# A change to a kernel

A Trainium2 kernel in Tile. Each change is traced through the code before it is run; then its result is given, and at the end why.

## The inputs

From the reference program:

~~~python
D_MODEL = 1024
BATCH = 1
SEQ = 256
DEPTH = 2
GRID_W = 64
CTX_LEN = 256
RET_HEADS = 4
RET_DK = 128
RET_DV = 128
RET_CHUNK = 128
NA_HEADS = 8
NA_DH = 64
NA_WIN_R = 8
NA_WIN_C = 16
NA_QB = NA_WIN_C
NA_KBW = 2 * NA_WIN_C
POOL_SIZES = (2, 4, 8, 16)
POOL_GROUP = D_MODEL // len(POOL_SIZES)
MOE_GROUPS = 4
MOE_PER_GROUP = 8
MOE_EXPERTS = MOE_GROUPS * MOE_PER_GROUP
MOE_HIDDEN = D_MODEL // 2
MOE_TOPK = 2
ROPE_BASE = 10000.0
LN_EPS = 1e-5
N_MOD = 6
DEEPNORM_ALPHA = (2 * DEPTH) ** 0.25
DEEPNORM_BETA = (8 * DEPTH) ** -0.25
RET_QKW = RET_HEADS * RET_DK
RET_VW = RET_HEADS * RET_DV
NA_W = NA_HEADS * NA_DH
MIX_W = RET_VW + NA_W
OFF_RK = 0
OFF_RV = OFF_RK + RET_QKW
OFF_NK = OFF_RV + RET_VW
OFF_NV = OFF_NK + NA_W
KV_COLS = OFF_NV + NA_W
OFF_RQ = KV_COLS
OFF_RG = OFF_RQ + RET_QKW
OFF_NQ = OFF_RG + RET_VW
IN_COLS = OFF_NQ + NA_W
kernel_name = 'hybrid_retention_natten_pool_hmoe_dit'
_drawn_inputs = setup_inputs
def setup_inputs(seed: int = 0) -> dict:
    key = jax.random.key(seed)
    ks = jax.random.split(key, 21)
    f32 = jnp.float32
    def nrm(k, shape, scale):
        return jax.random.normal(k, shape, f32) * scale
    n_ab = (DEPTH + 1) // 2
    n_pool = DEPTH // 2
    base_log_decay = -(5.0 + jnp.arange(RET_HEADS, dtype=f32)) * jnp.log(2.0)
    return {
        'x': nrm(ks[0], (BATCH, SEQ, D_MODEL), 1.0),
        'c': nrm(ks[1], (BATCH, D_MODEL), 1.0),
        'ctx': nrm(ks[2], (BATCH, CTX_LEN, D_MODEL), 1.0),
        'c_ctx': nrm(ks[3], (D_MODEL,), 1.0),
        'w_mod': nrm(ks[4], (DEPTH, D_MODEL, N_MOD * D_MODEL), 0.5 * D_MODEL ** -0.5),
        'b_mod': nrm(ks[5], (DEPTH, N_MOD * D_MODEL), 0.02),
        'ln_g': 1.0 + nrm(ks[6], (DEPTH, 2, D_MODEL), 0.02),
        'ln_b': nrm(ks[7], (DEPTH, 2, D_MODEL), 0.02),
        'ab_w_in': nrm(ks[8], (n_ab, D_MODEL, IN_COLS), D_MODEL ** -0.5),
        'ab_w_out': nrm(ks[9], (n_ab, MIX_W, D_MODEL), DEEPNORM_BETA * MIX_W ** -0.5),
        'ab_log_decay': base_log_decay + nrm(ks[10], (n_ab, 2, RET_HEADS), 0.05),
        'ab_rpb': nrm(ks[11], (n_ab, NA_HEADS, 2 * NA_WIN_R - 1, 2 * NA_WIN_C - 1), 0.1),
        'pool_w': nrm(ks[12], (n_pool, len(POOL_SIZES), POOL_GROUP, POOL_GROUP), DEEPNORM_BETA * POOL_GROUP ** -0.5),
        'pool_scale': 1.0 + nrm(ks[13], (n_pool, D_MODEL), 0.1),
        'moe_w_r1': nrm(ks[14], (DEPTH, D_MODEL, MOE_GROUPS), D_MODEL ** -0.5),
        'moe_b_r1': nrm(ks[15], (DEPTH, MOE_GROUPS), 0.01),
        'moe_w_r2': nrm(ks[16], (DEPTH, MOE_GROUPS, D_MODEL, MOE_PER_GROUP), D_MODEL ** -0.5),
        'moe_b_r2': nrm(ks[17], (DEPTH, MOE_GROUPS, MOE_PER_GROUP), 0.01),
        'moe_w_gate': nrm(ks[18], (DEPTH, MOE_EXPERTS, D_MODEL, MOE_HIDDEN), D_MODEL ** -0.5),
        'moe_w_up': nrm(ks[19], (DEPTH, MOE_EXPERTS, D_MODEL, MOE_HIDDEN), D_MODEL ** -0.5),
        'moe_w_down': nrm(ks[20], (DEPTH, MOE_EXPERTS, MOE_HIDDEN, D_MODEL), DEEPNORM_BETA * MOE_HIDDEN ** -0.5),
    }
def setup_inputs(seed=0):
    import zlib
    import numpy as np
    out = dict(_drawn_inputs(seed))
    spreads = {}
    factors = {'ctx': 2.889,
     'b_mod': 4.933,
     'ab_log_decay': 24.008,
     'ab_rpb': 64.0,
     'pool_scale': 5.708,
     'moe_b_r1': 200.0,
     'moe_b_r2': 47.877}
    for name, (base, spread) in spreads.items():
        noise = np.random.default_rng([zlib.crc32(name.encode()), seed]).standard_normal(out[name].shape)
        drawn = base * np.exp(spread * noise) if base else spread * noise
        out[name] = jnp.asarray(drawn.astype(out[name].dtype))
    for name, factor in factors.items():
        out[name] = (out[name] * factor).astype(out[name].dtype)
    return out
~~~

## The kernel

This version passes the check below. Parts that the changes do not touch are left out, as marked.

~~~python
import math
from contextlib import ExitStack
import numpy as np
import concourse.bass as bass
import concourse.tile as tile
from concourse import mybir
from concourse._compat import with_exitstack
F32 = mybir.dt.float32
I32 = mybir.dt.int32
F32R = mybir.dt.float32r
AF = mybir.ActivationFunctionType
ALU = mybir.AluOpType
AX = mybir.AxisListType
PSUM = bass.MemoryType.PSUM
P = 128
SEQ = 256
D = 1024
NJ = 8
GRID_W = 64
HR = 4
# ... lines 21 to 27 left out
NB = 136
# ... lines 29 to 42 left out
    for tt in range(2):
# ... lines 44 to 80 left out
def kern(ctx: ExitStack, tc: tile.TileContext, x, c, cx, c_ctx, w_mod, b_mod, ln, w_in, w_out,
         log_decay, bias, pool_w, pool_scale, wr, br, w_gate, w_up, w_down, consts, band, out):
    nc = tc.nc
    V, S, G, T = nc.vector, nc.scalar, nc.gpsimd, nc.tensor
    keep = ctx.enter_context(tc.tile_pool(name="keep", bufs=1))
# ... lines 86 to 89 left out
    kc = keep.tile([P, C_END], F32, name="kc")
    h = keep.tile([P, 2, D], F32, name="h")
    tp = keep.tile([P, 2, NJ, P], F32, name="tp")
    one1 = keep.tile([P, 1], F32, name="one1")
    ones = one1.to_broadcast([P, P])
    scc = keep.tile([P, 2, NJ], F32, name="scc")
    rows = keep.tile([P, D], F32, name="rows")
    zb = keep.tile([P, 2], mybir.dt.bfloat16, name="zb")
    bm = keep.tile([96, P], F32, name="bm")
    mods = dpool.tile([2, 6 * D], F32, name="mods")
    fus = dpool.tile([4, 2, D], F32, name="fus")
    ident = kc[:, C_ID:C_ID + P]
# ... lines 102 to 105 left out
    def bc():
        return ring.tile([P, D], F32, tag="bc", name="bc")
    nrow = [0]
    def row_load(src):
        n = src.shape[0]
        r = -(-nrow[0] // n) * n % 4
        nrow[0] = r + n
        G.dma_start(out=rows.rearrange("(g r) n -> g r n", r=32)[r:r + n, 0, :], in_=src)
        return range(r, r + n)
    def row_cast(rs):
        ts = []
        for r in rs:
            t = bc()
            G.partition_broadcast(t, rows[32 * r:32 * r + 1, :], channels=P)
            ts.append(t)
        return ts
    def bvec(src):
        return row_cast(row_load(src))
# ... lines 124 to 133 stand in the diff
            nc.sync.dma_start(out=w[0].rearrange("p (j n) -> p j n", j=NJ), in_=src)
        else:
            for k in range(2):
                nc.sync.dma_start(out=w[k].rearrange("p (j n) -> p j n", j=4), in_=src[:, 4 * k:4 * k + 4])
    def mod_piece(pp, w, L, m, half, col=None, cs=None, summed=False):
        lo = m * D + half * 512
        wj = w if summed else [v[:, 512 * j:512 * j + 512] for v in w for j in range(NJ // len(w))]
        r = 4 * (12 * L + 2 * m + half)
        pm = pp.tile([P, 512], F32, tag="ps", name="pm")
        for g in range(4):
            T.matmul(pm[32 * g:32 * g + 32, 0:P], ident[0:96, r + g:r + g + 1].to_broadcast([96, 32]), bm, start=True, stop=False)
        for j in range(len(wj)):
            cj = ones[:, 0:32] if summed else scc[:, 0, j:j + 1].to_broadcast([P, 32]) if col is None else cs[:, j, :]
            for g in range(4):
                T.matmul(pm[32 * g:32 * g + 32, 0:P], cj, wj[j][:, g * P:g * P + P], start=False, stop=j == len(wj) - 1)
# ... lines 149 to 153 left out
        if col is not None:
            pt = pp.tile([P, 512], F32, tag="ps", name="pt")
            T.transpose(pt[:, 0:P], mr, ident)
            V.tensor_copy(col[:, :, 4 * half:4 * half + 4], pt[:, 0:P].rearrange("p (g s r) -> p s g r", g=4, s=2)[:, :, :, 0])
        else:
            G.dma_start(out=mods[L, lo:lo + 512].rearrange("(g n) -> g n", g=4), in_=mr.rearrange("(g r) n -> g r n", r=32)[:, 0, :])
    def fuse(f, i, L, which, m):
        f = f[0:8, 0:512].rearrange("p (k n) -> p k n", k=4)
        G.dma_start(out=f[:, 0:2, :], in_=ln[L, which].rearrange("k (a b) -> a k b", a=8))
        G.dma_start(out=f[:, 2:4, :], in_=mods[L if which == 0 else L + 1, m * D:(m + 2) * D].rearrange("(k a b) -> a k b", k=2, a=8))
        G.tensor_mul(f[:, 0, :], f[:, 0, :], f[:, 3, :])
        G.tensor_mul(f[:, 1, :], f[:, 1, :], f[:, 3, :])
        G.tensor_add(f[:, 1, :], f[:, 1, :], f[:, 2, :])
        G.dma_start(out=fus[i].rearrange("k (a b) -> a k b", a=8), in_=f[:, 0:2, :])
    def layer_norm(z, g, b, dst, xn=True, done=None, rest=None):
        def as_z(ap, z):
            return ap.rearrange("p (a n) -> p a n", a=2) if len(z.shape) == 3 else ap
        st = keep.tile([P, 2, 2, 6], F32, tag="lnst", name="lnst")
        mv = keep.tile([P, 2, 2], F32, tag="lnmv", name="lnmv")
        rs = keep.tile([P, 2, 2], F32, tag="lnrs", name="lnrs")
        for tt in range(2):
            zs = [z(tt, hf) for hf in range(2)]
            for hf in range(2):
                V.bn_stats(out=st[:, tt, hf, :], in_=zs[hf])
            V.bn_aggr(out=mv[:, tt, :], in_=st[:, tt, :, :].rearrange("p a b -> p (a b)"))
            r0, r1 = rs[:, tt, 0:1], rs[:, tt, 1:2]
            V.tensor_scalar(out=r0, in0=mv[:, tt, 1:2], scalar1=EPS, scalar2=None, op0=ALU.add)
            V.reciprocal(r0, r0)
            S.activation(r0, r0, AF.Sqrt)
            for hf in range(2):
                sl = slice(hf * 512, hf * 512 + 512)
                o, cut = dst(tt, hf)
                z_ = zs[hf]
                if len(z_.shape) == 3:
                    V.scalar_tensor_tensor(out=as_z(o, z_), in0=z_, scalar=mv[:, tt, 0:1], in1=as_z(g[:, sl], z_), op0=ALU.subtract, op1=ALU.mult)
                else:
                    V.scalar_tensor_tensor(out=o, in0=cut(z_), scalar=mv[:, tt, 0:1], in1=cut(g[:, sl]), op0=ALU.subtract, op1=ALU.mult)
            if rest:
                rest(tt, r0)
            for hf in range(0 if rest else 2):
                sl = slice(hf * 512, hf * 512 + 512)
# ... lines 195 to 205 stand in the diff
            zh, yv = h[:, tt, sl], y[tt, hf]
            if gate is not None:
                V.tensor_mul(yv, yv, gate[:, sl])
            if len(yv.shape) == 3:
                z3 = zh.rearrange("p (a n) -> p a n", a=2)
                V.scalar_tensor_tensor(out=z3, in0=z3, scalar=ALPHA, in1=yv, op0=ALU.mult, op1=ALU.add)
            else:
# ... lines 213 to 224 stand in the diff
        return tp[:, tt, 4 * hf:4 * hf + 4, :].rearrange("p j a -> p (j a)"), lambda v: v
    def flat_h(tt, hf):
        return h[:, tt, hf * 512:hf * 512 + 512], lambda v: v
    wgf = w_gate.rearrange("l e d h -> (l e) d h")
    wuf = w_up.rearrange("l e d h -> (l e) d h")
    wdf = w_down.rearrange("l e d h -> (l e) d h")
    slots = {}
    nslot = [0]
    def slot_at(k):
        if k not in slots:
            slots[k] = big_tile("slot")
        return slots[k]
    def slot():
        nslot[0] += 1
        return slot_at((nslot[0] - 1) % NSLOT)
    def expert_parts(eid, cond=None):
        kw = {} if cond is None else {"cond": cond}
        views = []
        def gu(hf):
            wv = slot().rearrange("p (m j n) -> p m j n", m=2, j=4)
            for m, src in ((0, wgf), (1, wuf)):
                s = src[bass.ds(eid, 1)].rearrange("o (p j) n -> p (o j) n", j=NJ)[:, 4 * hf:4 * hf + 4, :]
# ... lines 247 to 258 left out
    with ExitStack() as ax:
        at = ax.enter_context(tc.tile_pool(name="att", bufs=1))
        wk = ax.enter_context(tc.tile_pool(name="attw", bufs=2))
        pp = ax.enter_context(tc.tile_pool(name="attps", bufs=8, space=PSUM))
        def ps():
            return pp.tile([P, 512], F32, tag="ps", name="ps")
        hhi, hlo = [big_tile(f"h{i}", F32R).rearrange("p (j n) -> p j n", j=NJ) for i in range(2)]
# ... lines 266 to 277 left out
        cs = bq[:, 2048:2304].rearrange("p (j r) -> p j r", j=NJ)
        hraw = [t.rearrange("p (j n) -> p j n", j=NJ) for t in (bv_[:, 0:2048], bk[:, 2048:4096])]
        yT = tp.rearrange("p t j a -> p (t j a)").rearrange("p (j n) -> p j n", j=NJ)
        dd = tp.rearrange("p t j a -> p (t j a)").rearrange("p (k t n) -> p k t n", k=4, t=2)
        cc = at.tile([P, 2, NJ], F32, name="cc")
        nc.sync.dma_start(out=cc[:, 0, :], in_=c[0].rearrange("(p j) -> p j", j=NJ))
        nc.sync.dma_start(out=cc[:, 1, :], in_=c_ctx.rearrange("(p j) -> p j", j=NJ))
        ld = at.tile([P, 8], F32, name="ld")
        S.dma_start(out=ld, in_=log_decay[0].rearrange("a b -> (a b)").unsqueeze(0).partition_broadcast(P))
        S.dma_start(out=bm, in_=b_mod.rearrange("l (a b) -> (l a) b", b=P))
        V.memset(one1, 1.0)
        V.memset(zb, 0.0)
        side = []
        def pump(n):
            for _ in range(n):
                if side:
                    side.pop(0)()
        def split(raw, k):
            for i in range(2):
                sl = slice(1024 * i, 1024 * i + 1024)
                S.copy(whi[:, k, sl], raw[:, sl])
                V.tensor_sub(wlo[:, k, sl], raw[:, sl], whi[:, k, sl].bitcast(F32))
# ... lines 300 to 315 left out
        def turn(src, dst, lo, scale):
            def fin():
                pt = ps()
                for hh in range(HR):
                    T.transpose(pt[:, hh * P:hh * P + P], src[:, hh, :], ident)
                S.mul(dst[:, :, lo:lo + P], pt.rearrange("p (h n) -> p h n", h=HR), scale)
            side.append(fin)
        def rope(p, tt, dst, scale):
            p = p.rearrange("p (h d) -> p h d", h=HR)
            co = kc[:, C_COS + 64 * tt:C_COS + 64 * tt + 64].unsqueeze(1).to_broadcast([P, HR, 64])
            si = kc[:, C_SIN + 64 * tt:C_SIN + 64 * tt + 64].unsqueeze(1).to_broadcast([P, HR, 64])
# ... lines 327 to 334 left out
            G.tensor_sub(o[:, :, 0:64], o[:, :, 0:64], a)
            G.tensor_add(o[:, :, 64:128], o[:, :, 64:128], b)
            turn(o, dst, tt * P, scale)
        def rk_out(i, p):
            if i < 2:
                rope(p, i, rkT, 1.0)
            else:
                rt = bc()[:, 0:512]
                S.copy(rt, p)
                turn(rt.rearrange("p (h d) -> p h d", h=HR), rkT, i * P, 1.0)
        rg = tp[:, 0].rearrange("p j a -> p (j a)").rearrange("p (t n) -> p t n", t=2)
        blocks = [
            (0, [tok(t) for t in range(4)], rk_out, (0, 0, 0, 0), (0, 0, 1, 1)),
            (4, [tok(t) for t in range(2)], lambda i, p: rope(p, i, rqT, RET_SCALE), (0, 0), (1, 1)),
            (2, [feat(f, 512) for f in range(4)], lambda i, p: S.copy(nkT[:, i, :], p), (1, 1, 0, 0), (0, 0, 0, 0)),
            (6, [feat(f, 256) for f in range(4)], lambda i, p: S.mul(nqT[:, i, :], p[:, 0:256], 0.125), (0, 0, 0, 0), (0, 0, 0, 0)),
            (3, [tok(t) for t in range(4)], lambda i, p: S.copy(nv[:, i, :], p), (1, 1, 1, 1), (0, 1, 0, 1)),
            (1, [tok(t) for t in range(4)], lambda i, p: S.copy(rv[:, i, :], p), (1, 1, 1, 1), (1, 1, 1, 1)),
            (5, [tok(t) for t in range(2)], lambda i, p: S.activation(rg[:, i, :], p, AF.Silu), (1, 1), (1, 1)),
        ]
        soft, bxs = {}, {}
        def na_scores(f, qt):
            if qt == 0:
                bxs[f] = wk.tile([P, 16, GRID_W], F32, tag="bx", name="bx")
                G.dma_start(out=bxs[f], in_=bias[:, f])
            pr = [ps(), ps()]
            for e in range(2):
                T.matmul(pr[e], nqT[64 * e:64 * e + 64, f, qt * P:qt * P + P], nkT[64 * e:64 * e + 64, f, :], start=True, stop=True)
            for e in range(2):
                s = wk.tile([P, 512], F32, tag="nas", name="nas", bufs=4)
                mx = wk.tile([P, 4], F32, tag="namx", name="namx", bufs=4)
                bf = bxs[f].rearrange("p a b -> p (a b)")
                o = (6 * e + 2 - 2 * qt) * GRID_W
                step = 12 * GRID_W - o
                bv = bf[:, o:o + 256].unsqueeze(1).to_broadcast([P, 2, 256])
                ap_ = [list(a_) for a_ in bv.ap]
                ap_[1][0] = step
# ... lines 372 to 374 left out
                S.activation(s, s, AF.Exp, scale=-1.0, bias=mx[:, 0:1], accum_out=mx[:, 1:2])
                V.reciprocal(mx[:, 2:3], mx[:, 1:2])
                S.mul(s, s, mx[:, 2:3])
                soft[f, qt, e] = s
        def na_trans(f, qt):
            for e in range(2):
                s = soft.pop((f, qt, e))
                pt = ps()
                for k in range(4):
                    T.transpose(pt[:, k * P:k * P + P], s[:, k * P:k * P + P], ident)
                S.copy(pTt[e][:, :, qt * P:qt * P + P], pt.rearrange("p (k n) -> p k n", k=4))
        def na_out(f):
            po = ps()
# ... lines 388 to 406 left out
        def ret_scores(hh):
            for a in range(2):
                p = ps()
# ... lines 410 to 413 left out
        def ret_out(hh):
            if not rpo:
                rpo.extend([ps(), ps()])
# ... lines 417 to 420 left out
        st = at.tile([P, 2, HR, 6], F32, name="st")
        mv = at.tile([P, 2, HR, 2], F32, name="mv")
        rs = at.tile([P, 2, HR], F32, name="rs")
        def ret_norm(tt):
            for hh in range(HR):
                V.bn_stats(out=st[:, tt, hh, :], in_=rpo[tt][:, hh * P:hh * P + P])
                V.bn_aggr(out=mv[:, tt, hh, :], in_=st[:, tt, hh, :])
            V.tensor_scalar(out=rs[:, tt, :], in0=mv[:, tt, :, 1], scalar1=EPS, scalar2=None, op0=ALU.add)
            V.reciprocal(rs[:, tt, :], rs[:, tt, :])
            S.activation(rs[:, tt, :], rs[:, tt, :], AF.Sqrt)
            for hh in range(HR):
                sl = slice(hh * P, hh * P + P)
                V.scalar_tensor_tensor(out=rg[:, tt, sl], in0=rpo[tt][:, sl], scalar=mv[:, tt, hh, 0:1], in1=rg[:, tt, sl],
                                       op0=ALU.subtract, op1=ALU.mult)
                V.tensor_scalar(out=rg[:, tt, sl], in0=rg[:, tt, sl], scalar1=rs[:, tt, hh:hh + 1], scalar2=None, op0=ALU.mult)
        def ret_trans():
            pts = []
            for tt in range(2):
                pts.append(ps())
                for hh in range(HR):
                    T.transpose(pts[tt][:, hh * P:hh * P + P], rg[:, tt, hh * P:hh * P + P], ident)
            for tt in range(2):
                pt = pts[tt].rearrange("p (h n) -> p h n", h=HR)
                S.copy(yy[0][:, 0, 0:4, tt * P:tt * P + P], pt)
                V.tensor_sub(yy[0][:, 1, 0:4, tt * P:tt * P + P], pt, yy[0][:, 0, 0:4, tt * P:tt * P + P].bitcast(F32))
        shs = at.tile([P, 2, 2, NJ], F32, name="shs")
        WO = (2, 3, 0, 1)
        steps = [(0, 0), (1, 0), (0, 1), (1, 1)] + [(n, k) for n in range(2, len(blocks)) for k in range(2)]
        items = [("m", 0, 1, 0), ("m", 0, 0, 0), ("w", 0, 0), ("w", 4, 0), ("m", 0, 1, 1), ("m", 0, 0, 1)]
        mq = [("m", 0, m, hf) for m in range(2, 6) for hf in range(2)] + [("m", 1, m, hf) for m in (0, 1, 2, 5, 3) for hf in range(2)]
        for t in range(2, len(steps)):
            nm = (0, 0, 0, 0, 1, 1, 1, 2, 2, 2, 2, 2, 2, 1)[t]
            items += [("w", blocks[steps[t][0]][0], steps[t][1])] + mq[:nm]
# ... lines 454 to 481 left out
        def take(kind, use):
            it, us = ready.pop(0)
# ... lines 484 to 488 left out
        def mod_sum(us, L, m, hf):
            t1 = wk.tile([P, 512], F32, tag="ms1", name="ms", bufs=MSB)
            for j in range(8):
                w, cj = us[j // 4][:, 512 * (j % 4):512 * (j % 4) + 512], scc[:, 0, j:j + 1]
                if j == 0:
                    V.tensor_scalar(out=t1, in0=w, scalar1=cj, scalar2=None, op0=ALU.mult)
                else:
                    V.scalar_tensor_tensor(out=t1, in0=w, scalar=cj, in1=t1, op0=ALU.mult, op1=ALU.add)
            rs_ = [t1]
            late.append(lambda: mod_piece(pp, rs_, L, m, hf, summed=True))
        def do_mods():
            while late:
                late.pop(0)()
            while ready and ready[0][0][0] == "m":
                take("m", mod_sum)
        def mod_col():
            take("m", lambda us, L, m, hf: mod_piece(pp, us, L, m, hf, col=shs[:, m], cs=cs))
# ... lines 506 to 511 left out
        S.activation(scc, cc, AF.Silu)
        for s in range(2):
            V.tensor_copy(cs[:, :, 16 * s:16 * s + 16], scc[:, s, :].unsqueeze(2).to_broadcast([P, NJ, 16]))
        ee = at.tile([P, 8], F32, name="ee")
        S.activation(ee, ld, AF.Exp)
        ea = at.tile([P, 8], F32, name="ea")
        V.tensor_scalar(out=ea, in0=ee, scalar1=0.5, scalar2=None, op0=ALU.min)
        z = at.tile([P, 8], F32, name="z")
        V.tensor_scalar(out=z, in0=ea, scalar1=-1.0, scalar2=2.0, op0=ALU.mult, op1=ALU.add)
# ... lines 521 to 531 left out
        V.tensor_scalar(out=lg, in0=lg, scalar1=-2.0, scalar2=None, op0=ALU.mult)
        eb = at.tile([P, 8], F32, name="eb")
        V.tensor_scalar(out=eb, in0=ee, scalar1=0.5, scalar2=None, op0=ALU.max)
        V.tensor_scalar(out=eb, in0=eb, scalar1=-1.0, scalar2=1.0, op0=ALU.mult, op1=ALU.add)
        S.activation(eb, eb, AF.Ln)
        big = at.tile([P, 8], I32, name="big")
        V.tensor_scalar(out=big, in0=ee, scalar1=0.5, scalar2=None, op0=ALU.is_ge)
        V.copy_predicated(lg, big, eb)
        lg256 = at.tile([P, 8], F32, name="lg256")
        V.tensor_scalar(out=lg256, in0=lg, scalar1=256.0, scalar2=None, op0=ALU.mult)
        nlg = at.tile([P, 8], F32, name="nlg")
        V.tensor_scalar(out=nlg, in0=lg, scalar1=-1.0, scalar2=None, op0=ALU.mult)
        di = dd[:, 0].bitcast(I32)
        df, dp, dn = dd[:, 1], dd[:, 2], dd[:, 3]
        G.iota(di, pattern=[[-P, 2], [1, SEQ]], base=0, channel_multiplier=-1)
        V.tensor_copy(df, di)
        V.tensor_scalar(out=dp, in0=df, scalar1=0.0, scalar2=None, op0=ALU.max)
        V.tensor_scalar(out=dn, in0=df, scalar1=0.0, scalar2=-1.0, op0=ALU.min, op1=ALU.mult)
        def decay(hh):
            f, b = slice(hh, hh + 1), slice(4 + hh, 5 + hh)
# ... lines 552 to 554 left out
            S.activation(dh[:, 0:2, :], dp, AF.Exp, scale=lg[:, f])
            S.activation(ta, dn, AF.Exp, scale=lg[:, b])
            V.tensor_mul(dh[:, 0:2, :], dh[:, 0:2, :], ta)
            for tt in range(2):
                V.tensor_add(dh[:, tt, tt * P:tt * P + P], dh[:, tt, tt * P:tt * P + P], ident)
            S.activation(dh[:, 2:4, :], df, AF.Exp, scale=lg[:, f], bias=lg256[:, f])
            S.activation(tb, df, AF.Exp, scale=nlg[:, b], bias=lg256[:, b])
            V.tensor_add(dh[:, 2:4, :], dh[:, 2:4, :], tb)
        def to_feat(src, dst):
            for j0 in range(0, NJ, 2):
                pt = ps()
                for j in (j0, j0 + 1):
                    for tt in range(2):
                        T.transpose(pt[:, (j - j0) * 256 + tt * P:(j - j0) * 256 + tt * P + P],
                                    src[:, tt, j * P:j * P + P], ident)
                V.tensor_copy(dst[:, j0:j0 + 2, :], pt.rearrange("p (j n) -> p j n", j=2))
        def modulate(s, hf):
            sl = slice(256 * s, 256 * s + 256)
            raw = hraw[s]
            for j in range(4 * hf, 4 * hf + 4):
                if s:
                    S.activation(raw[:, j, :], raw[:, j, :], AF.Identity, scale=shs[:, 1, s, j:j + 1], bias=shs[:, 0, s, j:j + 1])
                else:
                    V.tensor_scalar(out=raw[:, j, :], in0=raw[:, j, :], scalar1=shs[:, 1, s, j:j + 1], scalar2=shs[:, 0, s, j:j + 1],
                                    op0=ALU.mult, op1=ALU.add)
                S.copy(hhi[:, j, sl], raw[:, j, :])
                V.tensor_sub(hlo[:, j, sl], raw[:, j, :], hhi[:, j, sl].bitcast(F32))
# ... lines 582 to 589 left out
        acc = {n: [None] * len(blocks[n][1]) for n in range(len(blocks))}
        def step(t, some=None):
            n, k = steps[t]
            _, outs, way, *pumps = blocks[n]
            for i in some or range(len(outs)):
                if k == 0:
                    acc[n][i] = ps()
                outs[i](acc[n][i], k, parts_of(t % 2))
                if k:
                    way(i, acc[n][i])
                pump(pumps[k][i])
        step(0, (0, 1))
        to_feat(hx, hraw[1])
        modulate(1, 0)
        step(1)
        step(0, (2,))
        mod_col()
        mod_col()
        step(0, (3,))
# ... lines 609 to 613 left out
        for t in range(2, len(steps)):
            step(t)
            if t + 2 < len(steps):
# ... lines 617 to 628 left out
        yy.append(big_tile("yy", F32R).rearrange("p (k j n) -> p k j n", k=2, j=NJ))
# ... lines 630 to 637 left out
        for j in range(4, 8):
            S.copy(yy[0][:, 0, j, :], yT[:, j, :])
            V.tensor_sub(yy[0][:, 1, j, :], yT[:, j, :], yy[0][:, 0, j, :].bitcast(F32))
        m1 = [(4, 0, 7), (4, 1, 8)]
        for m, hf, k in m1[:2]:
# ... lines 643 to 647 left out
        gf, bf = bvec(fus[0])
        ret_norm(0)
        ret_norm(1)
        ys = {(tt, hf): ps() for tt in range(2) for hf in range(2)}
        for k in range(4):
            w = [v[:, k % 2, :].rearrange("p (j n) -> p j n", j=2) for v in (whi, wlo)]
            for tt in range(2):
                for hf in range(2):
                    js = [2 * WO[k], 2 * WO[k] + 1]
                    three(ys[tt, hf], [[yy[0][:, i, j, tt * P:tt * P + P] for i in range(2)] for j in js],
# ... lines 658 to 662 left out
        for m, hf, k in m1[2:]:
# ... lines 664 to 666 left out
        for m, hf, k in m1[:2]:
            mod_piece(pp, [slot_at(k)], 1, m, hf)
        layer_norm(add_h(ys, gate), gf, bf, perm_dst)
        gate = mod_bc(0, 5)
    mo = ctx.enter_context(tc.tile_pool(name="mo", bufs=1))
    pa = ctx.enter_context(tc.tile_pool(name="accps", bufs=1, space=PSUM))
    pp = ctx.enter_context(tc.tile_pool(name="mops", bufs=ROT, space=PSUM))
    def ps():
        return pp.tile([P, 512], F32, tag="ps", name="ps")
    gate4 = mo.tile([P, 256], F32, name="gate4")
    def quarters(gate):
        for g in range(4):
            r = slice(32 * g, 32 * g + 32)
            G.tensor_copy(gate4[r, :], gate[r, g * 256:g * 256 + 256])
        return gate4
    zero = zb[:, 0:1].to_broadcast([P, P])
    alphai = mo.tile([P, P], F32, name="alphai")
    G.tensor_scalar(out=alphai, in0=ident, scalar1=ALPHA, scalar2=None, op0=ALU.mult)
    def several(n, shape, name):
        return turns([mo.tile(shape, F32, name=f"{name}{i}") for i in range(n)])
# ... lines 687 to 690 left out
            at_[0] += 1
            return ts[at_[0] % n]
        return nxt
    se_t = several(2, [P, 2, 32], "se")
    wse_t = several(2, [P, 2, 4, 32], "wse")
    xg_t = several(1, [P, 256], "xg")
    xT_t = several(2, [P, 256], "xT")
    ct_t = several(2, [P, 2, P], "ct")
    z_t = several(1, [P, 512], "zst")
    def xT_r():
        return z_t()[:, 0:256]
    def ct_r():
        return z_t()[:, 256:512].rearrange("p (t n) -> p t n", t=2)
    sg_t = several(1, [P, P], "sg")
# ... lines 705 to 718 stand in the diff
            tT = []
            for j0 in (0, 4):
                pt = ps()
                for j in range(4):
                    T.transpose(pt[:, j * P:j * P + P], tp[:, tt, j0 + j, :], ident)
                tT.append(s_t())
# ... lines 725 to 732 stand in the diff
        used = [0]
        def t_(shape):
            n = math.prod(shape)
            v = rt[:, used[0]:used[0] + n]
            used[0] += n
            if len(shape) == 1:
                return v
            ax = " ".join("abcd"[:len(shape)])
            return v.rearrange(f"p ({ax}) -> p {ax}", **dict(zip("abcd", shape)))
        def rank(v, n, lo):
            cm, eq, rk = t_([2, n, n]), t_([2, n, n]), t_([2, n])
            li = v.unsqueeze(3).to_broadcast([P, 2, n, n])
            lj = v.unsqueeze(2).to_broadcast([P, 2, n, n])
            V.tensor_tensor(out=eq, in0=lj, in1=li, op=ALU.is_equal)
            V.tensor_mul(eq, eq, kc[:, lo:lo + n * n].rearrange("p (a b) -> p a b", a=n).unsqueeze(1).to_broadcast([P, 2, n, n]))
# ... lines 748 to 751 left out
        lg4 = lgt[:, :, 0:4]
        mx = t_([2])
        V.tensor_reduce(out=mx, in_=lg4, axis=AX.X, op=ALU.max)
        ex4 = t_([2, 4])
        V.tensor_tensor(out=ex4, in0=lg4, in1=mx.unsqueeze(2).to_broadcast([P, 2, 4]), op=ALU.subtract)
        S.activation(ex4, ex4, AF.Exp)
        gh = t_([2, 4])
        V.tensor_scalar(out=gh, in0=rank(lg4, 4, C_LT4), scalar1=0.0, scalar2=None, op0=ALU.is_equal)
        gt_ = t_([2])
        V.tensor_reduce(out=gt_, in_=ex4, axis=AX.X, op=ALU.add)
        V.reciprocal(gt_, gt_)
        sel, l8 = t_([2, 8]), t_([2, 8, 4])
        V.tensor_tensor(out=l8, in0=lgt[:, :, 4:36].rearrange("p t (g e) -> p t e g", g=4),
                        in1=gh.unsqueeze(2).to_broadcast([P, 2, 8, 4]), op=ALU.mult)
        V.tensor_reduce(out=sel, in_=l8, axis=AX.X, op=ALU.add)
        v1, v2, tv = t_([2]), t_([2]), t_([2, 8])
        V.tensor_reduce(out=v1, in_=sel, axis=AX.X, op=ALU.max)
        rk8 = rank(sel, 8, C_LT8)
        o1, o2 = t_([2, 8]), t_([2, 8])
        V.tensor_scalar(out=o2, in0=rk8, scalar1=1.0, scalar2=None, op0=ALU.is_equal)
        V.tensor_mul(tv, o2, sel)
        V.tensor_reduce(out=v2, in_=tv, axis=AX.X, op=ALU.add)
        V.tensor_sub(v2, v2, v1)
        e2 = t_([2])
        S.activation(e2, v2, AF.Exp)
        V.tensor_scalar(out=o1, in0=rk8, scalar1=0.0, scalar2=None, op0=ALU.is_equal)
# ... lines 778 to 780 left out
        V.tensor_tensor(out=AW[:, 0], in0=gh.unsqueeze(3).to_broadcast([P, 2, 4, 8]),
                        in1=o12.unsqueeze(2).to_broadcast([P, 2, 4, 8]), op=ALU.mult)
        def a_(k, tt):
            return AW[:, k, tt].rearrange("p a b -> p (a b)")
        pr = ps()
# ... lines 786 to 788 left out
        vs = mo.tile([P, 2, 2, 4], F32, tag="vs", name="vs")
        V.scalar_tensor_tensor(out=vs[:, 0], in0=pr[:, 0:8].rearrange("p (t e) -> p t e", t=2), scalar=1.0, in1=AW[:, 0, :, 0, 0:4],
                               op0=ALU.add, op1=ALU.mult)
        V.tensor_scalar(out=vs[:, 0], in0=vs[:, 0], scalar1=-1.0, scalar2=None, op0=ALU.add)
        w1, w2, ws, wb = t_([2]), t_([2]), t_([2, 8]), t_([2, 8])
        V.tensor_scalar(out=w1, in0=e2, scalar1=1.0, scalar2=None, op0=ALU.add)
# ... lines 795 to 797 left out
        V.tensor_tensor(out=ws, in0=o1, in1=w1.unsqueeze(2).to_broadcast([P, 2, 8]), op=ALU.mult)
        V.tensor_tensor(out=wb, in0=o2, in1=w2.unsqueeze(2).to_broadcast([P, 2, 8]), op=ALU.mult)
        V.tensor_add(ws, ws, wb)
        V.tensor_tensor(out=AW[:, 1], in0=gh.unsqueeze(3).to_broadcast([P, 2, 4, 8]),
                        in1=ws.unsqueeze(2).to_broadcast([P, 2, 4, 8]), op=ALU.mult)
        V.tensor_copy(vs[:, 1], AW[:, 1, :, 0, 0:4])
        def sort():
            pc = ps()
# ... lines 806 to 809 left out
            prk = ps()
# ... lines 811 to 813 left out
            pat = ps()
            for k in range(2):
                for tt in range(2):
                    T.transpose(pat[0:32, (2 * k + tt) * P:(2 * k + tt) * P + P], a_(k, tt), ident)
            keyr = mo.tile([32, 32], F32, tag="keyr", name="keyr")
            V.scalar_tensor_tensor(out=keyr, in0=pc[0:32, 0:32], scalar=32.0, in1=kc[0:32, C_KROW:C_KROW + 32], op0=ALU.mult, op1=ALU.add)
            ccol = mo.tile([32, 64], F32, tag="ccol", name="ccol")
            V.tensor_copy(ccol[:, 0:32], pc[0:32, 32:33].to_broadcast([32, 32]))
            V.tensor_scalar(out=ccol[:, 32:64], in0=kc[0:32, C_KCOL + 1:C_KCOL + 2].to_broadcast([32, 32]), scalar1=float(L * NE), scalar2=None, op0=ALU.add)
            keyc = mo.tile([32, 1], F32, tag="keyc", name="keyc")
            V.scalar_tensor_tensor(out=keyc, in0=ccol[:, 0:1], scalar=32.0, in1=kc[0:32, C_KCOL:C_KCOL + 1], op0=ALU.mult, op1=ALU.add)
            gtm = mo.tile([32, 32], F32, tag="gtm", name="gtm")
            V.tensor_scalar(out=gtm, in0=keyr, scalar1=keyc, scalar2=None, op0=ALU.is_gt)
            posc = mo.tile([32, 1], F32, tag="posc", name="posc")
            V.reduce_sum(out=posc, in_=gtm, axis=AX.X)
            pm = mo.tile([32, 32], F32, tag="pm", name="pm")
            V.tensor_scalar(out=pm, in0=iota[0:32, 0:32], scalar1=posc, scalar2=None, op0=ALU.is_equal)
            yield
            pi = ps()
# ... lines 833 to 837 left out
            V.scalar_tensor_tensor(out=vt, in0=prk[0:32, 0:256].rearrange("p (t n) -> p t n", t=2), scalar=1.0, in1=awt[:, 0], op0=ALU.add, op1=ALU.mult)
            V.tensor_scalar(out=vt, in0=vt, scalar1=-1.0, scalar2=None, op0=ALU.add)
            pv = ps()
# ... lines 841 to 843 left out
            vw = mo.tile([P, 2, 2, 32], F32, tag="vw", name="vw")
            V.tensor_copy(vw, pv[:, 0:128].rearrange("p (k t n) -> p k t n", k=2, t=2))
            ci = mo.tile([32, 65], I32, tag="ci", name="ci")
# ... lines 847 to 852 left out
    def gather(vw, p, k):
# ... lines 854 to 856 left out
        for tt in range(2):
            V.tensor_scalar(out=se[:, tt, :], in0=io, scalar1=vw[:, 0, tt, p:p + 1], scalar2=None, op0=ALU.is_equal)
        for tt in range(2):
            V.tensor_scalar(out=wse[:, tt], in0=io.unsqueeze(1).to_broadcast([P, 4, 32]), scalar1=vw[:, 0, tt, p:p + 1],
                            scalar2=vw[:, 1, tt, p:p + 1], op0=ALU.is_equal, op1=ALU.mult)
        pg = ps()
        for tt in range(2):
# ... lines 864 to 869 left out
    def flip(xg, wse, xT_t=xT_t, ct_t=ct_t):
        pc = ps()
        for tt in range(2):
            T.transpose(pc[:, tt * P:tt * P + P], wse[:, tt].rearrange("p q t -> p (q t)"), ident)
        ct = ct_t()
        S.copy(ct, pc[:, 0:256].rearrange("p (t n) -> p t n", t=2))
        pt = ps()
        for a in range(2):
            T.transpose(pt[:, a * P:a * P + P], xg[:, a * P:a * P + P], ident)
        xT = xT_t()
        V.tensor_copy(xT, pt[:, 0:256])
        return xT, ct
    def gate_up(ws):
        return lambda j: ws[j // 4][:, :, j % 4, :]
    def hidden(wj, xT, js=range(NJ)):
        pu = ps()
        for i, j in enumerate(js):
            w = wj(j)
            lt = xT[:, (j % 2) * P + 32 * (j // 2):(j % 2) * P + 32 * (j // 2) + 32]
            for g in range(4):
                T.matmul(pu[32 * g:32 * g + 32, 0:256].rearrange("p (m n) -> p m n", m=2), lt,
                         w[:, :, 128 * g:128 * g + 128], start=i == 0, stop=i == NJ - 1)
        sg = sg_t()
        S.activation(sg, pu[:, 0:P], AF.Silu)
# ... lines 894 to 904 stand in the diff
        for q in range(4):
            w = wq(q)
            for g in range(4):
# ... lines 908 to 917 stand in the diff
        def up(j):
            w = staged[:, 512:1536].rearrange("p (m n) -> p m n", m=2)
            for m, src in ((0, wgf), (1, wuf)):
                G.dma_start(out=w[:, m:m + 1, :], in_=src[bass.ds(e, 1)].rearrange("o (p j) n -> p (o j) n", j=NJ)[:, j:j + 1, :])
            return w
        def dn(q):
            w = staged[:, 512:1536]
            G.dma_start(out=w.unsqueeze(1), in_=wdf[bass.ds(e, 1)].rearrange("o (g p) n -> p (o g) n", p=P)[:, q:q + 1, :])
            return w
        hTt = flip_h(hidden(up, xT), hT_r)
        down(dn, hTt, gate, ysb)
        scatter(ct, ysb, acc)
    ORDER = [0, 1, 2, 12, 13, 3, 14, 26, 15, 4, 16, 27, 17, 5, 18, 28, 19, 6, 20, 29, 21, 7, 22, 30, 23, 8, 24, 31, 25, 11, 10, 9]
    OVER_AT = 20
    def max_chunks(p):
        if p < NSTATIC:
            return 8
        return -(-min(256, 512 // (p - NSTATIC + 1)) // 32)
# ... lines 936 to 947 stand in the diff
            if nxt[0] == len(seq):
                return None
            p = seq[nxt[0]]
            nxt[0] += 1
            e = nc.sync.value_load(ci[0:1, 32 + p:33 + p], min_val=L * NE, max_val=L * NE + NE - 1)
            n_ = nc.sync.value_load(ci[0:1, p:p + 1], min_val=0, max_val=256)
            parts, loaded[p] = expert_parts(e, cond=n_ > 0)
            for q in parts[:2]:
                q()
            return parts[2]
        def rest(p, n, k):
            with tc.If(n > 32 * k):
                over(L, vw, ci, p, k, acc, gate, spare)
                if k + 1 < max_chunks(p):
                    rest(p, n, k + 1)
        runs = [(i, p, k, k + 1 == PIECES[p]) for i, p in enumerate(ORDER) for k in range(PIECES[p])]
        nx = flip(*gather(vs, 0, 0))
        for r, (i, p, k, final) in enumerate(runs):
            ws = loaded[p]
            xT, ct = nx
            if r == 0:
                next(sort)
            hg = hidden(gate_up(ws), xT)
            if r == 0:
                vw, ci = next(sort)
            if r + 1 < len(runs):
                _, pn, kn, _ = runs[r + 1]
                g = gather(vs if pn < NSTATIC else vw, pn, kn)
            hTt = flip_h(hg)
            if r + 1 < len(runs):
                nx = flip(*g)
            last = None
            if final:
                last = more()
# ... lines 982 to 997 stand in the diff
                    for p_ in ORDER:
                        if max_chunks(p_) > PIECES[p_]:
                            rest(p_, count(p_), PIECES[p_])
        return acc
# ... lines 1002 to 1008 stand in the diff
        G.tensor_mul(f3[:, 0, :], f3[:, 0, :], f3[:, 1, :])
        G.dma_start(out=fus[3, 0].rearrange("(a b) -> a b", a=8), in_=f3[:, 0, :])
        fuse(bc(), 1, 0, 1, 0)
# ... lines 1012 to 1017 stand in the diff
    def mid0():
        for m, hf, k in m1[2:]:
            mod_piece(pp, [slot_at(k)], 1, m, hf)
        for q in pre_parts[5:]:
            q()
    lnr = []
    acc = moe(0, pre, quarters(gate), {3: hook0, 7: hook0b}, mid0)
    gf, bf, gate2 = lnb
    bw = slot().rearrange("p (a b) -> p a b", a=2)
    nc.sync.dma_start(out=bw[:, 0, 0:8 * NB], in_=band.rearrange("p a b c -> p (a b c)"))
    nc.sync.dma_start(out=bw[:, 1, :].rearrange("p (x n) -> p x n", x=8),
                      in_=pool_w[0].rearrange("g (b p) n -> p (g b) n", p=P))
    bd = bw[:, 0, 0:8 * NB].rearrange("p (t g n) -> p t g n", t=2, g=4)
    pw = bw[:, 1, :].rearrange("p (g b n) -> p g b n", g=4, b=2)
    hm = tp.rearrange("p t j a -> p t (j a)")
    parts, pre = [], []
    for e in range(NSTATIC):
        p_, v_ = expert_parts(NE + e)
        parts += p_
        pre.append(v_)
    for q in parts[:8]:
        q()
    pzs = [ps() for g in range(4)]
    for pz in pzs:
        T.matmul(pz, zero, zb[:, 0:1].to_broadcast([P, 512]), start=True, stop=False)
    def windows(src, tt, last):
        for cb in range(8):
            n0 = (cb % 2) * 256 + tt * (SEQ - NB)
# ... lines 1046 to 1056 stand in the diff
        S.copy(zT[g], pzs[g])
    acc = acc_tile()
# ... lines 1059 to 1073 stand in the diff
    layer_norm(acc_half(acc), gf, bf, flat_h, xn=False,
               done=lambda tt: nc.sync.dma_start(out=out[0, tt * P:tt * P + P, :], in_=h[:, tt, :]))
RET_SCALE = 128 ** -0.5
def arrays_of(inputs):
    a = {k: np.ascontiguousarray(v) for k, v in inputs.items()}
    k, band = make_consts()
    w1 = a.pop('moe_w_r1')
    w2 = a.pop('moe_w_r2')
    b1 = a.pop('moe_b_r1')
    b2 = a.pop('moe_b_r2')
    wr = np.concatenate([w1, w2.transpose(0, 2, 1, 3).reshape(2, D, 32)], axis=2)
    br = np.concatenate([b1, b2.reshape(2, 32)], axis=1)
    return [('x', a['x']), ('c', a['c']), ('ctx', a['ctx']), ('c_ctx', a['c_ctx']), ('w_mod', a['w_mod']),
            ('b_mod', a['b_mod']), ('ln', np.stack([a['ln_g'], a['ln_b']], axis=2)), ('ab_w_in', a['ab_w_in']),
            ('ab_w_out', a['ab_w_out']), ('ab_log_decay', a['ab_log_decay']), ('ab_rpb', lay_bias(a['ab_rpb'])),
            ('pool_w', a['pool_w']), ('pool_scale', a['pool_scale']),
            ('wr', np.ascontiguousarray(wr.reshape(2, P, NJ, 36))), ('br', np.ascontiguousarray(br)),
            ('moe_w_gate', a['moe_w_gate']), ('moe_w_up', a['moe_w_up']), ('moe_w_down', a['moe_w_down']),
            ('consts', k), ('band', band)]
_OUTS = [((1, SEQ, D), 'float32')]
# ... lines 1094 to 1107 left out
~~~

## The check

Each version is built for the chip and then run in the instruction-level simulator with its race detector on. The run must end, and the outputs must be finite and agree with the reference within bounds. A version can fail by a data race, a semaphore race, a deadlock, NaN or inf, wrong values, a read of memory that it has not written, or a refusal by the build. The simulator fills memory that was never written with NaN and refuses most reads of bytes that still belong to an earlier tile. Tile gives a tile its slot at its first write; tiles of one tag take their slots in the order in which the code first writes them, while other ready work may be reordered; a deadlock over slots is found when the kernel is built.

## Change 1, to the kernel above

~~~diff
--- before.py
+++ after.py
@@ -124,10 +124,10 @@
     def mod_bc(L, m):
         return bvec(mods[L:L + 1, m * D:(m + 1) * D])[0]
     wrt = keep.tile([P, NJ, 36], F32, name="wrt")
-    brt = keep.tile([P, 36], F32, name="brt")
+    brt = keep.tile([36, 1], F32, name="brt")
     def router_weights(L):
         G.dma_start(out=wrt, in_=wr[L])
-        G.dma_start(out=brt, in_=br[L:L + 1, :].partition_broadcast(P))
+        G.dma_start(out=brt, in_=br[L].rearrange("(p n) -> p n", n=1))
     def mod_load(w, L, m, half):
         src = w_mod[L, :, m * D + half * 512:m * D + half * 512 + 512].rearrange("(p j) n -> p j n", j=NJ)
         if len(w) == 1:
@@ -195,11 +195,12 @@
                 o, cut = dst(tt, hf)
                 V.scalar_tensor_tensor(out=o, in0=o, scalar=r0, in1=cut(b[:, sl]), op0=ALU.mult, op1=ALU.add)
             if xn:
-                V.scalar_tensor_tensor(out=r1, in0=mv[:, tt, 0:1], scalar=-1.0, in1=r0, op0=ALU.mult, op1=ALU.mult)
+                end = V.scalar_tensor_tensor(out=r1, in0=mv[:, tt, 0:1], scalar=-1.0, in1=r0, op0=ALU.mult, op1=ALU.mult)
                 for hf in range(2):
                     S.activation(as_z(h[:, tt, hf * 512:hf * 512 + 512], zs[hf]), zs[hf], AF.Identity, scale=r0, bias=r1)
             if done:
                 done(tt)
+        return end if xn else None
     def add_h(y, gate=None):
         def z(tt, hf):
             sl = slice(hf * 512, hf * 512 + 512)
@@ -213,12 +214,12 @@
                 V.scalar_tensor_tensor(out=zh, in0=zh, scalar=ALPHA, in1=yv, op0=ALU.mult, op1=ALU.add)
             return zh
         return z
-    def finish_h(L, which, eng, rs=None):
+    def finish_h(L, which, rs=None, w=1024):
         g, b = row_cast(row_load(ln[L, which]) if rs is None else rs)
-        for tt in range(2):
-            e = eng[tt] if type(eng) is tuple else eng
-            e.tensor_mul(h[:, tt, :], h[:, tt, :], g)
-            e.tensor_add(h[:, tt, :], h[:, tt, :], b)
+        def step(f, t, tt, sl):
+            f(h[:, tt, sl], h[:, tt, sl], t[:, sl])
+        return [lambda f=f, t=t, tt=tt, n=n: step(f, t, tt, slice(n, n + w))
+                for tt in range(2) for f, t in ((V.tensor_mul, g), (V.tensor_add, b)) for n in range(0, D, w)]
     def perm_dst(tt, hf):
         return tp[:, tt, :, 64 * hf:64 * hf + 64].rearrange("p j a -> p a j"), lambda v: v.rearrange("p (a j) -> p a j", j=NJ)
     def flat(tt, hf):
@@ -705,14 +706,17 @@
     hg_t = several(1, [P, P], "hg")
     hT_t = several(1, [P, P], "hTt")
     hT_r = several(1, [P, P], "hTr")
+    tick = mo.tile([1, 1], F32, name="tick")
     staged = mo.tile([P, 1536], F32, name="ysb")
     stages = [staged[:, 512 * i:512 * i + 512] for i in range(3)]
     s_t = turns(stages)
     y_t = turns([stages[0][:, 256 * i:256 * i + 256] for i in range(2)])
     def acc_tile():
-        return pa.tile([P, 2048], F32, tag="acc", name="acc").rearrange("p (g t n) -> p g t n", g=4, t=2)
+        return pa.tile([P, 2048], F32, tag="acc", name="acc").rearrange("p (t n) -> p t n", t=2)
     def acc_half(acc):
-        return lambda tt, hf: acc[:, 2 * hf:2 * hf + 2, tt, :]
+        return lambda tt, hf: acc[:, tt, hf * 512:hf * 512 + 512]
+    def acc_part(acc, tt, g):
+        return acc[:, tt, g * 256:g * 256 + 256]
     def route(L, mid):
         lgt = mo.tile([P, 2, 36], F32, tag="lgt", name="lgt")
         for tt in range(2):
@@ -725,8 +729,12 @@
                 S.copy(tT[-1], pt)
             pl = ps()
             for j in range(NJ):
-                T.matmul(pl[:, 0:36], tT[j // 4][:, (j % 4) * P:(j % 4) * P + P], wrt[:, j, :], start=j == 0, stop=j == NJ - 1)
-            V.tensor_add(lgt[:, tt, :], pl[:, 0:36], brt)
+                T.matmul(pl[0:36, 0:P], wrt[:, j, :], tT[j // 4][:, (j % 4) * P:(j % 4) * P + P], start=j == 0, stop=j == NJ - 1)
+            lT = sg_t()[0:36, :]
+            S.activation(lT, pl[0:36, 0:P], AF.Identity, bias=brt)
+            pl = ps()
+            T.transpose(pl[:, 0:36], lT, ident[0:36, 0:36])
+            V.tensor_copy(lgt[:, tt, :], pl[:, 0:36])
         if mid:
             mid()
         rt = bc()
@@ -894,11 +902,12 @@
         hg = hg_t()
         V.tensor_mul(hg, sg, pu[:, P:2 * P])
         return hg
+    anchor = [None]
     def flip_h(hg, hT_t=hT_t):
         ph = ps()
         T.transpose(ph[:, 0:P], hg, ident)
         hTt = hT_t()
-        V.tensor_copy(hTt, ph[:, 0:P])
+        anchor[0] = V.tensor_copy(hTt, ph[:, 0:P])
         return hTt
     def down(wq, hTt, gate, ysb):
         py = ps()
@@ -908,10 +917,10 @@
                 T.matmul(py[32 * g:32 * g + 32, 0:256], hTt[:, 32 * q:32 * q + 32], w[:, g * 256:g * 256 + 256], start=q == 0, stop=q == 3)
         V.tensor_mul(ysb, py[:, 0:256], gate)
     def scatter(ct, ysb, acc, last=False):
-        for tt in range(2):
+        for turn in range(2):
             for g in range(4):
-                r = slice(32 * g, 32 * g + 32)
-                T.matmul(acc[:, g, tt, :], ct[r, tt, :], ysb[r, :], start=False, stop=last and tt == 1)
+                r, tt = slice(32 * g, 32 * g + 32), (g + turn) % 2
+                T.matmul(acc_part(acc, tt, g), ct[r, tt, :], ysb[r, :], start=False, stop=last and turn == 1)
     def over(L, vw, ci, p, k, acc, gate, ysb):
         e = G.value_load(ci[0:1, 32 + p:33 + p], min_val=L * NE, max_val=L * NE + NE - 1)
         xT, ct = flip(*gather(vw, p, k), xT_r, ct_r)
@@ -936,12 +945,14 @@
     def moe(L, pre, gate, hooks, mid=None):
         vs, sort = route(L, mid)
         acc = acc_tile()
-        for g in range(4):
-            T.matmul(acc[:, g].rearrange("p t n -> p (t n)"), zero, zb[:, 0:1].to_broadcast([P, 512]), start=True, stop=False)
+        for tt in range(2):
+            for hf in range(2):
+                T.matmul(acc_half(acc)(tt, hf), zero, zb[:, 0:1].to_broadcast([P, 512]), start=True, stop=False)
         loaded = {p: pre[p] for p in range(NSTATIC)}
         seq = ORDER
         nxt = [NSTATIC]
         vw, ci = None, None
+        todo = []
         def count(p):
             return nc.values_load(ci[0:1, p:p + 1], min_val=0, max_val=256)
         def more():
@@ -982,16 +993,21 @@
             ysb = y_t()
             down(lambda q: ws[2][:, q, :], hTt, gate, ysb)
             scatter(ct, ysb, acc, last=r + 1 == len(runs))
+            if todo:
+                with tc.issue_after(anchor[0].ins):
+                    todo.pop(0)()
             if not final:
                 continue
             if last:
                 last()
             if i in hooks:
-                hooks[i]()
+                now = G.tensor_copy(tick, hTt[0:1, 0:1])
+                with tc.issue_after(now.ins):
+                    todo = todo + (hooks[i]() or [])
             if i == 10:
                 for tt in range(2):
                     for g in range(4):
-                        T.matmul(acc[:, g, tt, :], alphai, h[:, tt, g * 256:g * 256 + 256], start=False, stop=False)
+                        T.matmul(acc_part(acc, tt, g), alphai, h[:, tt, g * 256:g * 256 + 256], start=False, stop=False)
             if i == OVER_AT:
                 spare = y_t()
                 with tc.If(nc.values_load(ci[0:1, 64:65], min_val=0, max_val=256) > 0, preferred_fallthrough_block=False):
@@ -1002,7 +1018,7 @@
     lnb = []
     def hook0():
         router_weights(1)
-        finish_h(0, 0, G)
+        steps = finish_h(0, 0, w=512)
         f3 = bc()[0:8, 0:256].rearrange("p (k n) -> p k n", k=2)
         G.dma_start(out=f3[:, 0, :], in_=mods[1, 2 * D:3 * D].rearrange("(a b) -> a b", a=8))
         G.dma_start(out=f3[:, 1, :], in_=pool_scale[0].rearrange("(a b) -> a b", a=8))
@@ -1012,6 +1028,7 @@
         fuse(bc(), 2, 1, 0, 3)
         lnb.extend(bvec(fus[1]))
         lnb.extend(bvec(fus[3, 0:1]))
+        return steps
     def hook0b():
         lnr.append(row_load(fus[2]))
         lnr.append(row_load(ln[0, 1]))
@@ -1046,11 +1063,13 @@
             T.matmul(pzs[cb // 2][:, n0:n0 + NB], src[:, cb * P:cb * P + P], bd[:, tt, cb // 2, :], start=False, stop=last and cb % 2 == 1)
     for tt in range(2):
         windows(bf, tt, False)
-    layer_norm(acc_half(acc), gf, bf, flat, rest=lambda tt, r0: S.mul(bd[:, tt], bd[:, tt], r0))
+    end = layer_norm(acc_half(acc), gf, bf, flat, rest=lambda tt, r0: S.mul(bd[:, tt], bd[:, tt], r0))
     for tt in range(2):
         windows(hm[:, tt], tt, tt == 1)
-    V.tensor_mul(pw, pw, gate2.rearrange("p (g n) -> p g n", g=4).unsqueeze(2).to_broadcast([P, 4, 2, 256]))
-    finish_h(0, 1, V, lnr[1])
+    with tc.issue_after(end.ins):
+        V.tensor_mul(pw, pw, gate2.rearrange("p (g n) -> p g n", g=4).unsqueeze(2).to_broadcast([P, 4, 2, 256]))
+        for f in finish_h(0, 1, lnr[1]):
+            f()
     g2, b2 = row_cast(lnr[0])
     zT = [s_t(), s_t(), s_t(), z_t()]
     for g in range(4):
@@ -1059,15 +1078,16 @@
     for tt in range(2):
         for g in range(4):
             for b in range(2):
-                T.matmul(acc[:, g, tt, :], zT[g][:, b * 256 + tt * P:b * 256 + tt * P + P], pw[:, g, b, :], start=b == 0, stop=b == 1)
+                T.matmul(acc_part(acc, tt, g), zT[g][:, b * 256 + tt * P:b * 256 + tt * P + P], pw[:, g, b, :], start=b == 0, stop=b == 1)
     ys = {(tt, hf): acc_half(acc)(tt, hf) for tt in range(2) for hf in range(2)}
     for q in parts[8:]:
         q()
     layer_norm(add_h(ys), g2, b2, perm_dst)
     lnb = []
     def hook1():
-        finish_h(1, 0, G)
+        steps = finish_h(1, 0, w=512)
         lnb.extend(bvec(ln[1, 1]))
+        return steps
     gate = quarters(mod_bc(1, 5))
     acc = moe(1, pre, gate, {3: hook1})
     gf, bf = lnb
~~~

### Trace

1. Hunks in order.
- `brt` becomes [36, 1], loaded as a column.
- `layer_norm` returns `end`, the VectorE instruction writing `r1`.
- `finish_h` returns deferred VectorE steps on `h`; `g`, `b` stay `bc` tiles.
- New tile `tick`; `acc` view becomes (t, n) over the same 4 PSUM banks; `acc_part` is added.
- `route`: swapped matmul operands, bias on ScalarE into `sg`, one more `ps` tile, a transpose.
- `flip_h` records `anchor`.
- `scatter`: `tt = (g + turn) % 2`.
- `moe`: zeroing per (tt, hf), a `todo` queue, the `tick` copy, `issue_after`.
- `hook0`, `hook1` return steps of width 512.
- Pool layer: `issue_after(end.ins)`; matmuls write `acc_part`.

2. Router. `wrt[:, j, :]` is [128, 36] stationary, the `tT` slice [128, 128] moving, output `pl[0:36, 0:P]`: logits transposed, j = 0 with `start`, j = 7 with `stop`. The bias `brt` is [36, 1] on partitions 0–35, matching `lT`. `T.transpose(pl[:, 0:36], lT, ident[0:36, 0:36])` gives [128, 36]. `lT` is written by the activation before the transpose reads it, and `sg` is one tile, so the rewrite at tt = 1 is a tracked dependency. The sums equal the old ones up to rounding.

3. Bank layout. Old: bank = g, column tt·256. New: offset tt·1024 + g·256 floats, so bank = 2·tt + g // 2, column (g % 2)·256. `acc_half(tt, hf)` is bank 2·tt + hf, whole. The four zeroing matmuls cover banks 0, 1, 2, 3, each with `start=True` over 512 columns and 128 partitions, setting every written-bit. `acc_half` is now 2-D, so `layer_norm` takes `o, cut` with `cut(z_)`: identity for `flat` and `flat_h`, the (a, j) view for `perm_dst`, as for `h` halves. `add_h` takes its 2-D branch.

4. Pool matmuls. Order tt, g, b, with `start=b == 0`. tt = 0: g = 0 opens bank 0 columns 0–255 and completes b = 1; g = 1 then starts in bank 0 columns 256–511. The Trainium skill, "PSUM — Partial Sum Buffer", states that a first matmul clears bits over the bank, not data. g = 0 receives no later matmul, so its sum stands. tt = 1, g = 3 ends bank 3 likewise. No two groups are open together.

5. `scatter`. `ct[r, tt, :]` and `ysb[r, :]` start at partition 32·g, so g is the row tile; each output covers all 128 partitions.
Old: tt = 0, g = 0..3 → banks 0, 1, 2, 3; tt = 1 → banks 0, 1, 2, 3. Bank g only ever received row tile g.
New, turn 0: g = 0, tt = 0 → bank 0; g = 1, tt = 1 → bank 2; g = 2, tt = 0 → bank 1; g = 3, tt = 1 → bank 3.
Turn 1: g = 0, tt = 1 → bank 2; g = 1, tt = 0 → bank 0; g = 2, tt = 1 → bank 3; g = 3, tt = 0 → bank 1.
All eight (tt, g) pairs are covered once, so values are right. Within a turn the banks are distinct. Across turns, bank 0 gets row tile 0 (matmul 1) and row tile 1 (matmul 6); bank 2 gets row tile 1 (matmul 2) and row tile 0 (matmul 5); banks 1 and 3 get row tiles 2 and 3.

6. Is matmul 5 ordered after matmul 2 on bank 2? Their columns are disjoint (256–511 against 0–255), both are on TensorE, and no other engine's wait lies between: `ct` and `ysb` are complete before matmul 1. The same skill page states that different row tiles may not access one bank at once, that software must synchronise them, and that another address in the same bank and quadrant still collides. Tile gives two TensorE instructions queue order only, which does not suffice across row tiles. The Trainium skill, "TensorE: Matmul & The Clock Gate", says matmuls start and end in program order but that distinct row tiles run concurrently; that orders ends, not a start after an end. An indirect argument exists: matmul 5 shares row tile 0 with matmul 1. That ties it to matmul 1, not to matmul 2, which starts after matmul 1 and can still be writing bank 2. Matmul 6 follows matmul 2 in row tile 1, hence after matmul 1, so bank 0 is shielded; bank 2 is not, nor bank 3 (matmul 4, then matmul 7 tied only to matmul 3). Two unsynchronised row tiles write one bank in every `scatter` call, from r = 0 of layer 0.

7. Deferred steps. With w = 512: 2 tt × 2 ops × 2 slices = 8 steps, ordered mul, mul, add, add per tt; default arguments bind each lambda. The hook fires at the final run of i = 3, after that run's `if todo`. One step pops per later run. i = 4..10 is seven positions, each with `PIECES[p]` runs, and the `alphai` matmul on `h` follows the pop in the final run of i = 10. Eight pops need at least one of experts 13, 3, 14, 26, 15, 4, 16 to have two pieces. `PIECES` is in lines left out. With seven runs only, the bias add on `h[:, 1, 512:1024]` would land after the read.

8. `bc` slots in `hook0`. `g`, `b` now stay live until the last step, up to eight runs later. Written after them on GpSimd: `f3`, `fuse(bc(), 1, ...)`, `fuse(bc(), 2, ...)`, then `gf`, `bf`, `gate2`, the last three live to the end of the layer. A shortage makes the first write of a later `bc` tile wait until the VectorE steps release `g` or `b`. Those steps need `g`, `b` only, and after the hook the printed main loop needs GpSimd next at the `tick` copy and the `hook0b` loads of i = 7, and then at i = 20. No cycle appears in the printed lines; the `ring` depth is left out.

9. `tick`. `G.tensor_copy(tick, hTt[0:1, 0:1])` reads SBUF written by `flip_h` in the same run; GpSimd may read SBUF. `tick` is never read. `hook0b` returns None, absorbed by `or []`. `anchor[0]` is set by `flip_h` of the current run before the pop, and the `over` call inside `tc.If` is traced after the pop, then overwritten by the next run.

10. `end`. The pool `layer_norm` has xn true, so `end` is the tt = 1 write of `r1`. The `finish_h` steps read `h` after the ScalarE activations write it, a tracked dependency, and run in list order with w = 1024. The last `layer_norm` has `xn=False` and never evaluates `end`. `issue_after` edges all point backwards in program order, so they form no cycle among themselves.

11. Weighing. The router, layout, pool matmuls and `tick` close. The step count and `bc` depth rest on lines left out and show no fault in print. The printed lines show one fault present on every schedule: `scatter` now sends two row tiles into one PSUM bank (matmuls 2 and 5 on bank 2, 4 and 7 on bank 3) with queue order only, where the old layout kept one row tile per bank. It is met at the first `scatter` of layer 0. The forecast is a PSUM bank conflict reported as a data race; a pass is possible if three intervening matmuls count as separation.

Verdict before the run: it fails with a data race (chance of passing: 40 in 100).

### Result

The version failed with a data race.

~~~text
PsumBankConflict: PSUM bank conflict (core 0): PE WRITE(acc_2466) and the earlier PE WRITE(acc_2466) both use PSUM bank 2, partitions 0-31, and nothing orders them: the earlier instruction is PE instruction #1402 and engine PE is only synchronized with PE instructions through #1395. PSUM collision: two Tensor Engine matmuls from different row tiles (stationary operands at SBUF partitions 32 and 0, tiling mode 32x128) write the same PSUM bank quadrant (partitions 0-127 and 0-127) without ordering. The PE array runs different row tiles of one tiling mode concurrently; on trn2 this is NRT error 1004 (PSUM_COLLISION) at 4 or more fp32 columns per matmul and silently wrong sums at 1-2 columns.
Prior Instruction I-2639 :  PE Matmult out=[dt.float32@acc_2466_set+1280:[[2048, 128], [1, 256]]] in=[dt.float32@ysb_2358_set+49408:[[1536, 32], [1, 256]], dt.float32@ct1_2351_set+8320:[[256, 32], [1, 128]]] start_tensor_calc=False stop_tensor_calc=False tile_size=(32, 128) tile_position=(32, 0) 
Current Instruction I-2642 :  PE Matmult out=[dt.float32@acc_2466_set+1024:[[2048, 128], [1, 256]]] in=[dt.float32@ysb_2358_set+256:[[1536, 32], [1, 256]], dt.float32@ct1_2351_set+128:[[256, 32], [1, 128]]] start_tensor_calc=False stop_tensor_calc=False tile_size=(32, 128) tile_position=(0, 0) 
~~~

## Trying a fix

Steps 5 and 6 found it: current I-2642, row tile 0 at offset 1024, is matmul 5; prior I-2639, row tile 32 at 1280, is matmul 2; both bank 2. The (t, n) layout set it off. Returning bank g to row tile g needs no wait and frees any turn order.

~~~diff
--- before.py
+++ after.py
@@ -713,9 +713,9 @@
     y_t = turns([stages[0][:, 256 * i:256 * i + 256] for i in range(2)])
     def acc_tile():
-        return pa.tile([P, 2048], F32, tag="acc", name="acc").rearrange("p (t n) -> p t n", t=2)
+        return pa.tile([P, 2048], F32, tag="acc", name="acc").rearrange("p (g t n) -> p g t n", g=4, t=2)
     def acc_half(acc):
-        return lambda tt, hf: acc[:, tt, hf * 512:hf * 512 + 512]
+        return lambda tt, hf: acc[:, 2 * hf:2 * hf + 2, tt, :]
     def acc_part(acc, tt, g):
-        return acc[:, tt, g * 256:g * 256 + 256]
+        return acc[:, g, tt, :]
     def route(L, mid):
         lgt = mo.tile([P, 2, 36], F32, tag="lgt", name="lgt")
@@ -946,7 +946,6 @@
         vs, sort = route(L, mid)
         acc = acc_tile()
-        for tt in range(2):
-            for hf in range(2):
-                T.matmul(acc_half(acc)(tt, hf), zero, zb[:, 0:1].to_broadcast([P, 512]), start=True, stop=False)
+        for g in range(4):
+            T.matmul(acc[:, g].rearrange("p t n -> p (t n)"), zero, zb[:, 0:1].to_broadcast([P, 512]), start=True, stop=False)
         loaded = {p: pre[p] for p in range(NSTATIC)}
         seq = ORDER
~~~

Bank g now receives only row tile g in both turns of `scatter`, also through `over`, and four zeroing matmuls still cover all banks. `layer_norm` and `add_h` take their 3-D branches, which the passing kernel used. The rotation, deferred steps, `tick` and router remain. What weighs against a pass is a fault hidden behind the first: the eight steps against the run count before `alphai`, or the `bc` depth, both resting on left-out lines. Chance of passing: 85 in 100.

The patched version passed the check.

The pass confirms that `scatter` is clean with bank g fed by row tile g, and no hidden fault showed; the patched version was not run on a chip. The patch cures the fault and adds no ordering. It gives up the (t, n) view everywhere. The pool matmuls use all 128 partitions, so that view could return there and in `ys`. The doubts in this try's forecast, the step count and the `bc` depth, rested on left-out lines.

## Why change 1 failed

The rule comes from the Trainium skill, "PSUM — Partial Sum Buffer": different row tiles may not write one bank at once, and software must order them, which queue order does not do. The page and the message agree on error 1004 at 4 or more fp32 columns; these matmuls write 256, so a chip is exposed too. Before the change, `"p (g t n) -> p g t n"` kept each row tile of `scatter` in its own bank.

The trace in hindsight. Steps 5 and 6 decided it. One count is false: step 11 speaks of three intervening matmuls, but only two, matmuls 3 and 4, lie between matmuls 2 and 5. The forecast of a data race does not rest on that count, and the run settles its closing doubt for the checker: those two give no order.

Step 6's shield for bank 0 was an inference from row-tile order. Only queue order stands behind it, and the message does not judge it, since the pair on bank 2 comes first in issue order. The report stops there, so it says nothing of the pairs on banks 0, 1 and 3; the patched version has none of them in `scatter`.

Steps 7 and 8 left the step count and the `bc` depth open because of left-out lines. The patched version keeps the deferred steps and hooks and passed, so neither made the check fail.

To carry over. When a change re-lays a PSUM accumulator written by matmuls from different row tiles, list the bank, the quadrants of the output and the row tile of every matmul across the whole loop. Distinct banks within one turn are not enough: writes from different row tiles of one tiling mode into the same bank and quadrant need something beyond queue order to separate them. Here every output covers all four quadrants, so the bank alone decides.
